# A change to a kernel

A Trainium2 kernel in raw Bass. Each change is traced through the code before it is run; then its result is given, and at the end why.

## The inputs

From the reference program:

~~~python
D_MODEL = 1024
BATCH = 1
SEQ = 512
DEPTH = 2
GRID_W = 64
CTX_LEN = 256
N_MIXERS = 2
N_FNET_LAYERS = (DEPTH + 1) // 2
N_RWKV_LAYERS = DEPTH // 2
N_VRES_LAYERS = N_RWKV_LAYERS - 1
FNET_GROUPS = 4
FNET_GROUP_DIM = D_MODEL // FNET_GROUPS
HEAD_SIZE = 64
N_HEADS = D_MODEL // HEAD_SIZE
D_DECAY_LORA = 64
D_AAA_LORA = 64
D_MV_LORA = 32
D_GATE_LORA = 128
N_DIRS = 2
N_EXPERTS = 16
D_EXPERT = 1024
CAPACITY_FACTOR = 2
NORM_EPS = 1e-6
LNX_EPS = 64e-5
HEAD_DIM = 64
N_GROUP_HEADS = 4
GROUP_WIDTH = N_GROUP_HEADS * HEAD_DIM
MIX_WIDTH = 4 * GROUP_WIDTH
MLA_Q_RANK = 256
MLA_KV_RANK = 128
MLA_NOPE = 64
MLA_ROPE = 32
MLA_V = 64
SWA_KV_HEADS = 2
SWA_WINDOW = 128
IDX_HEADS = 8
IDX_DIM = 32
DSA_TOPK = 256
FOX_HEADS = 4
D_FF = 4 * D_MODEL
ROPE_THETA = 10000.0
Q_BLOCK = 128
EPS = 1e-6
IN_WIDTH = sum(IN_SPLITS)
_drawn_inputs = setup_inputs
def setup_inputs(seed=0):
    out = dict(first_inputs(seed))
    for name, value in second_inputs(seed + 1).items():
        if name != "x":
            out[name + "_2"] = value
    return out
def setup_inputs(seed=0):
    import zlib
    import numpy as np
    out = dict(_drawn_inputs(seed))
    spreads = {}
    factors = {'ada_b': 3.033,
     'fnet_bo': 7.535,
     'rw_w1': 3.38,
     'rw_w2': 3.361,
     'rw_lnx_b': 8.0,
     'mla_q_norm_2': 8.0,
     'mla_kv_norm_2': 5.794,
     'swa_sinks_2': 8.0,
     'fox_b_f_2': 3.88}
    for name, (base, spread) in spreads.items():
        noise = np.random.default_rng([zlib.crc32(name.encode()), seed]).standard_normal(out[name].shape)
        drawn = base * np.exp(spread * noise) if base else spread * noise
        out[name] = __import__('jax').numpy.asarray(drawn.astype(out[name].dtype))
    for name, factor in factors.items():
        out[name] = (out[name] * factor).astype(out[name].dtype)
    return out
~~~

## The kernel

This version passes the check below. Parts that the changes do not touch are left out, as marked.

~~~python
import concourse.bass as bass
from concourse import mybir
from contextlib import ExitStack, contextmanager
import itertools
import math
import numpy as np
D = 1024
KT = D // 128
NX, NC = 512, 256
NE = 16
CAPX, CAPC = 2 * NX // NE, 2 * NC // NE
FILL = CAPX + CAPC
# ... lines 13 to 20 left out
HEADS = 4
# ... lines 22 to 27 left out
for _name, _w in [("c", 16), ("ada_b", 96), ("norm_g", 32), ("fnet_bo", 8), ("final_g", 8), ("mix", 48),
                  ("rwp", 81), ("router", 256), ("layer2", 54), ("final2", 8)]:
    VEC[_name] = (_n, _n + _w)
# ... lines 31 to 34 left out
for _name, _w in [("ident", 128), ("ones", 128), ("headones", 128), ("iota_row", CAPX), ("rows", 6),
                  ("chunk", 780), ("level", 12 * CH), ("strict", 2 * CH), ("incl", 2 * CH),
                   ("eye2", CH)]:
    TAB1[_name] = (_n, _n + _w)
# ... lines 39 to 42 left out
for _name, _w in [("cos64", 512), ("sin64", 512), ("cos32", 512), ("sin32", 512), ("rot64", 128), ("rot32", 128),
                  ("causal", 512), ("hide", 256), ("hidden", 512), ("upto", 512)]:
    TAB2[_name] = (_n, _n + _w)
# ... lines 46 to 49 left out
for _name, _w in [("C", 2 * 129), ("S", 2 * 128), ("cx", 2 * 257), ("cc", 129), ("sx", 2 * 255), ("sc", 127), ("alt", 386), ("w128", 1024)]:
    FN[_name] = (_n, _n + _w)
    _n += _w
assert _n <= 4096
PER = {
    "expert_ctx": dict(slab=12, fed=1),
    "expert": dict(slab=6, more=6, fed=1),
# ... lines 57 to 62 left out
for _d in range(2):
    _a = 1 - _d
    _zs = iter([("z", _a, _j) for _j in range(1, NCH)])
# ... lines 66 to 68 left out
    RK_PE += [("L", _d, _l, _g) for _l in range(LOOPED) for _g in range(2)]
# ... lines 70 to 75 left out
    _zs = iter([("z", _a, _j) for _j in range(1, NCH - 1)])
# ... lines 77 to 85 left out
    LV_DVE += [("T", _d, 0, _b) for _b in range(3)] + [("T", _d, _l, _g) for _l in range(1, LEVELS + 1) for _g in range(2)]
    LV_ACT += [("mv", _d, 2)] + [("HT", _d, _l, _g) for _l in range(1, LEVELS) for _g in range(2)]
    LV_POOL += [("ni", _d, _b) for _b in range(3)]
# ... lines 89 to 92 left out
for _name in RK_PE:
    _k, _rest = _name[0], _name[1:]
    if _k == "pre":
        RK_READ[_name] = {(1, 0)[_rest[1]]: [("act", (("pw", "pwc")[_rest[1]], _rest[0]))],
                          (5, 2)[_rest[1]]: [("act", (("pa", "pac")[_rest[1]], _rest[0]))]}
    elif _k == "z":
        RK_READ[_name] = {6: [("dve", _name)]} if _rest[1] < 11 else {}
        if _rest[1] == GC:
            RK_READ[_name][7] = [("dve", ("yf", _rest[0]))]
    elif _k == "kv":
        RK_READ[_name] = {(3, 0, 3)[_rest[1]]: [("dve", ("bc",) + _rest)]}
        if _rest[1]:
            RK_READ[_name][(None, 2, 4)[_rest[1]]] = [("dve", ("y",) + _rest)]
    elif _k in ("bc", "y"):
        RK_READ[_name] = {}
    elif _k == "sb":
        RK_READ[_name] = {_b: [("act", ("nt",) + _rest), ("act", ("ba",) + _rest)] for _b in (4, 5)}
    elif _k == "sk":
        RK_READ[_name] = {_b: [("dve", ("kt",) + _rest)] for _b in (0, 1)}
    elif _k == "L":
        _d, _l, _g = _rest
        RK_READ[_name] = {4 * _g + _b: [("lvd", ("T", _d, _l + 1, _g))] if _b < 2 else [("lva", ("HT", _d, _l + 1, _g))] for _b in range(4)}
    elif _k == "HT":
        RK_READ[_name] = {(2, 0)[_rest[2]] + _b: [("lvd", ("T", _rest[0], LEVELS, _rest[2]))] for _b in range(2)}
    else:
        _by = {"mean": ("dve", ("cen",)), "gate": ("dve", ("res",)), "x0": ("lvd", ("T", _rest[0], 0, _rest[-1]) if _k == "x0" else ())}
        _by.update({"mv": ("lva", _name)} if _rest[-1:] == (2,) else {})
        _by.update({_q: ("dve", _name) for _q in ("ar", "bonus")})
        RK_READ[_name] = {RK_BANK[_k][_rest[-1] if _rest else 0]: [_by.get(_k, ("act", _name))]}
RK_FREE, _last = {}, {}
for _before in (1, 0):
    for _name in RK_PE:
        RK_FREE[_name] = {_b: [(_e, _s, _was - _before) for _e, _s in _steps] for _b in RK_READ[_name] if _b in _last
                          for _was, _steps in [_last[_b]]}
        for _b, _steps in RK_READ[_name].items():
            _last[_b] = (_before, _steps)
def rk_count(order, p, name):
    return p * len(order) + (len(order) + place_in(order, name))
def lv_count(order, p, name):
    return p * len(order) + place_in(order, name) + LV_FIRST * (order is LV_ACT)
VARIANTS = ("mla", "swa", "fox", "dsa")
ATTENTION = [(_v, _i) for _v in VARIANTS for _i in range(NX // 128)]
AT_PE, AT_DVE, AT_ACT = [], [], []
def _index(i, half):
    return [("ix", i, h) for h in range(4 * half, 4 * half + 4)]
AT_PE += [("vtb", 0), ("vtb", 1), ("x", "cqi0"), ("x", "cqi1"), ("rot", "cqi0"), ("x", "cki"), ("rot", "cqi1"), ("x", "acq0"),
          ("rot", "cki"), ("x", "acq1")] + _index(1, 0) + [("x", "ackv")] + _index(1, 1) + [("x", "akr"), ("ss", 0), ("ss", 1)]
AT_PE += _index(2, 0) + [("x", "bk")] + _index(2, 1) + [("rot", "akr"), ("x", "bq0"), ("rot", "bk")] + _index(3, 0)
AT_PE += [("uq", _j) for _j in range(6)] + [("va", 0), ("va", 1), ("rot", "bq0"), ("x", "bq1")] + _index(3, 1) + [("rot", "qr0")]
AT_PE += [("vta", 0), ("rot", "qr1"), ("rot", "bq1"), ("vta", 1), ("fg", 0), ("fg", 1), ("vta", 2), ("fg", 2), ("fg", 3), ("vta", 3)]
AT_PE += [("x", "cq0"), ("x", "cq1"), ("rot", "cq0"), ("x", "ck0"), ("rot", "cq1"), ("x", "ck1"), ("rot", "ck0"), ("x", "dq0"),
          ("rot", "ck1"), ("x", "dq1"), ("x", "dk0"), ("x", "dk1")]
AT_PE += [("L", 0, _h) for _h in range(HEADS)]
AT_ACT += [("vtb", 0), ("vtb", 1), ("lfe",), ("x", "acq0"), ("lfl",), ("x", "acq1")] + _index(1, 0) + [("x", "ackv")] + _index(1, 1)
AT_ACT += [("root",)] + _index(2, 0) + _index(2, 1) + _index(3, 0) + [("uq", 0), ("uq", 1), ("uq", 4), ("uq", 5), ("va", 0), ("va", 1)]
AT_ACT += _index(3, 1) + [("vta", 0), ("vta", 1), ("fg", 0), ("fg", 1), ("vta", 2), ("fg", 2), ("fg", 3), ("vta", 3)]
AT_ACT += [("x", "dq0"), ("x", "dq1"), ("x", "dk0"), ("x", "dk1")] + [("exp", 0, _h) for _h in range(HEADS)]
AT_DVE += [("u", "cqi0"), ("u", "cqi1"), ("lf", 0), ("r", "cqi0"), ("u", "cki"), ("r", "cqi1"), ("lf", 1), ("r", "cki"), ("lf", 2)]
AT_DVE += _index(1, 0) + _index(1, 1) + [("u", "akr")] + _index(2, 0) + [("u", "bk")] + _index(2, 1) + [("r", "akr"), ("nrm",)]
AT_DVE += [("u", "bq0"), ("r", "bk")] + _index(3, 0) + [("u", "qr0"), ("u", "qr1"), ("r", "bq0"), ("u", "bq1")] + _index(3, 1)
AT_DVE += [("r", "qr0"), ("r", "qr1"), ("r", "bq1"), ("keep", 1), ("keep", 2), ("u", "cq0"), ("u", "cq1"), ("r", "cq0")]
AT_DVE += [("u", "ck0"), ("r", "cq1"), ("u", "ck1"), ("r", "ck0"), ("r", "ck1"), ("keep", 3)] + [("red", 0, _h) for _h in range(HEADS)]
for _u in range(len(ATTENTION)):
    _more = _u + 1 < len(ATTENTION)
    AT_PE += [("T", _u, 0), ("T", _u, 1)] + [("L", _u + 1, 0), ("L", _u + 1, 1)] * _more
    AT_PE += [("T", _u, 2), ("T", _u, 3)] + [("L", _u + 1, 2), ("L", _u + 1, 3)] * _more + [("R", _u), ("A", _u)]
    AT_ACT += [("pt", _u, _h) for _h in range(HEADS)] + [("exp", _u + 1, 0), ("exp", _u + 1, 1)] * _more + [("rb", _u)]
    AT_ACT += [("exp", _u + 1, 2), ("exp", _u + 1, 3)] * _more
    AT_DVE += [("rs", _u)] + [("red", _u + 1, _h) for _h in range(HEADS)] * _more + [("ev", _u)]
TURNED = ["cqi0", "cqi1", "cki", "akr", "bk", "bq0", "qr0", "qr1", "bq1", "cq0", "cq1", "ck0", "ck1"]
AT_BANK, AT_FREE = {}, {}
# ... lines 164 to 170 stand in the diff
    if _name in (("uq", 2), ("uq", 3)):
        _by = ("dve", "u", TURNED[4 + _name[1]])
# ... lines 173 to 178 stand in the diff
    def __init__(self, order):
        self.order, self.last = order, 0
    def next(self, *name):
        at = place_in(self.order, name)
        n, self.last = at - self.last, at
        assert n > 0, name
        return n
    def one(self, *name):
        n = self.next(*name)
        assert n == 1, name
        return n
    def rest(self):
        n, self.last = len(self.order) - self.last, 0
        return n
class Tally:
    def __init__(self):
        self.n = 0
        self.loops = []
    def at(self, more=0):
        v = self.n + more
        for i, per in self.loops:
            v = i * per + v
        return v
# ... lines 202 to 234 left out
class Side:
    def __init__(self, eng, K):
        self.eng, self.K = eng, K
        self.t = {k: Tally() for k in ("slab", "filled", "fed", "asked", "answered", "nd", "na", "np", "more")}
        self.bank, self.width = 0, 8
# ... lines 240 to 247 left out
        self.bank = 0
# ... lines 249 to 256 left out
    def source(self):
        return "more" if self.doubled and (self.t["slab"].n + self.t["more"].n) % (2 * RING) >= RING else "slab"
    def slot(self):
        name = self.source()
        return self.t[name].n % RING + (RING if name == "more" else 0)
# ... lines 262 to 272 left out
    def loop(self, name, turns):
        first = {k: t.n for k, t in self.t.items()}
        with self.eng.Fori(0, turns) as i:
            for k, t in self.t.items():
                t.loops.append((i, PER.get(name, {}).get(k, 0)))
            yield i
            for k, t in self.t.items():
                t.loops.pop()
                got = t.n - first[k]
                if got and got != PER.get(name, {}).get(k, 0):
                    self.K.wrong.add((name, k, got))
                if got:
                    t.n = first[k] + PER.get(name, {}).get(k, 0) * turns
def build(nc, slabs_d, vecs_d, tabs1_d, tabs2_d, aux_d, lora_d, x_d, ctx_d, out_d, kv_d):
    f32 = mybir.dt.float32
    ALU = mybir.AluOpType
    ACT = mybir.ActivationFunctionType
    AX = mybir.AxisListType.X
    stack = ExitStack()
    with stack:
        def sb(name, shape):
            return stack.enter_context(nc.sbuf_tensor(name, shape, f32))
        def sem(name):
            return stack.enter_context(nc.semaphore(name))
        ring = [sb(f"ring{s}", [128, KT, HALF]) for s in range(RING)]
        resx, resc = sb("resx", [128, KT, NX]), sb("resc", [128, KT, NC])
        hx, hc = sb("hx", [128, KT, NX]), sb("hc", [128, KT, NC])
        vecs, tabs1 = sb("vecs_sb", [128, NVEC]), sb("tabs1_sb", [128, NTAB1])
        mod = sb("mod", [128, 2, 6, KT, 2])
        mods = mod[:, :, :, :, :].rearrange("p l j k c -> p (l j k) c")
        cell = sb("cell", [1, 1])[:, :]
        tiny = sb("tiny", [128, 1])[:, :]
# ... lines 305 to 310 stand in the diff
        kv_staged, kv_stored, k_loaded, v_loaded, g_loaded = (sem(n) for n in ("kv_staged", "kv_stored", "k_loaded", "v_loaded", "g_loaded"))
        ex_filled, ex_drained, ex_drained_act = (sem(n) for n in ("ex_filled", "ex_drained", "ex_drained_act"))
        norm_dve, norm_act, norm_pe, norm_pool = (sem(n) for n in ("norm_dve", "norm_act", "norm_pe", "norm_pool"))
        final_squared, gain_squared, final_added, final_summed = (sem(n) for n in ("final_squared", "gain_squared", "final_added", "final_summed"))
        squares_added, early_added = sem("squares_added"), sem("early_added")
        late_summed, late_copied, late_turned, late_placed, late_ready = (sem(n) for n in ("late_summed", "late_copied", "late_turned", "late_placed", "late_ready"))
        mix_filled, mix_drained = sem("mix_filled"), sem("mix_drained")
        ff_pe, ff_act, ff_drained, ff_made, ff_pool, ff_turned = (sem(n) for n in ("ff_pe", "ff_act", "ff_drained", "ff_made", "ff_pool", "ff_turned"))
        tok_filled, tok_drained, rows_stored = (sem(n) for n in ("tok_filled", "tok_drained", "rows_stored"))
        scattered, rows_back, act_steps = (sem(n) for n in ("scattered", "rows_back", "act_steps"))
        index_summed, index_ready, gathered, pool_steps = (sem(n) for n in ("index_summed", "index_ready", "gathered", "pool_steps"))
        slab_used, filled, drained, fed, mix_used = (sem(n) for n in ("slab_used", "filled", "drained", "fed", "mix_used"))
        asked, answered, tables_loaded, aux_loaded, stored = (sem(n) for n in ("asked", "answered", "tables_loaded", "aux_loaded", "stored"))
        class K:
            wrong = set()
            banks = P
        def vec(name):
            return vecs[:, VEC[name][0]:VEC[name][1]]
        def tab(name):
            return tabs1[:, TAB1[name][0]:TAB1[name][1]]
        def cut(whole, at, *shape):
            n = math.prod(shape)
            v = whole[:, at:at + n]
            if len(shape) == 2:
# ... lines 335 to 500 left out
        S, o = cut(work, o, HEADS, NX), o + HEADS * NX
        PT, o = cut(work, o, HEADS, NX), o + HEADS * NX
# ... lines 503 to 540 left out
        cumk = rcf.rearrange("p (h n) -> p h n", h=HEADS)
# ... lines 542 to 544 left out
        lf, o = cut(hcf, o, 4, HEADS), o + 16
        le, o = cut(hcf, o, 4, HEADS), o + 16
        sink, o = cut(hcf, o, HEADS), o + HEADS
        small, t8 = cut(hcf, o, 2), cut(hcf, o + 8, 8)
        o += 16
        lows, sums, esink = ([cut(hcf, o + at + HEADS * j, HEADS) for j in range(2)] for at in (0, 8, 16))
        rstd2, final_inv, final_root = (PT[:, j, :] for j in range(3))
        OT = hx
        VARIANTS_OUT = ("mla", "swa", "dsa", "fox")
        def span(v, i):
            return (128 * max(0, i - 1) if v == "swa" else 0), 128 * (i + 1)
        TURN = {"cqi0": (Fm, 10, 32, None), "cqi1": (Fm, 11, 32, None), "cki": (Fm, 17, 32, None), "akr": (Fm, 16, 32, None),
                "bk": (Fm, 5, 64, None), "bq0": (Fm, 3, 64, -64 ** -0.5), "bq1": (Fm, 4, 64, -64 ** -0.5),
                "qr0": (QR, 0, 32, -96 ** -0.5), "qr1": (QR, 1, 32, -96 ** -0.5), "cq0": (Fm, 6, 64, -64 ** -0.5),
                "cq1": (Fm, 7, 64, -64 ** -0.5), "ck0": (Fm, 8, 64, None), "ck1": (Fm, 9, 64, None)}
        PLAIN = {"acq0": 0, "acq1": 1, "ackv": 2, "dq0": 12, "dq1": 13, "dk0": 14, "dk1": 15}
        def rows_of(h):
            return slice(64 * (h % 2), 64 * (h % 2) + 64)
        def factors(v, h):
            return {"mla": [(QN[:, h // 2, :], KN[:, h // 2, :]), (QR[:, h // 2, :], Fm[:, 16, :])],
                    "swa": [(Fm[:, 3 + h // 2, :], Fm[:, 5, :])], "dsa": [(Fm[:, 6 + h // 2, :], Fm[:, 8 + h // 2, :])],
                    "fox": [(Fm[:, 12 + h // 2, :], Fm[:, 14 + h // 2, :])]}[v]
        def values(v, h):
            return {"mla": (VA, 64 * h), "swa": (VT, 64 * (h % 2)), "dsa": (VT, 128 + 64 * h), "fox": (VT, 384 + 64 * h)}[v]
        def at_done(engine, l, *name):
# ... lines 570 to 576 stand in the diff
            per = {c: len(order[c]) if isinstance(order, dict) else len(order) for c in (True, False)}
            names = order[l == 0] if isinstance(order, dict) else order
            return i * per[l == 0] + (first + (NE // 2 * per[True] if l else 0) + place_in(names, name))
        def ex_pe(l, i, name):
            return ex_count(EX_PE, l, i, name)
        def ex_dve(l, i, name):
            return ex_count(EX_DVE, l, i, name, len(EX_DVE[True]))
        def ex_act(l, i, name):
            return ex_count(EX_ACT, l, i, name)
        def ex_bank(l, name):
            return P[EX_BANK[l == 0][name][0]]
        MIX = {"w": 1, "a": 4, "g": 5, "k": 2, "v": 3, "r": 0}
        LORA = [(0, NC, NX, "w"), (1, 0, NC, "w"), (2, NC, NX, "a"), (3, 0, NC, "a"), (4, NC, NX, "g")]
        WIDE = [(what, half) for what in "kvr" for half in range(2)]
        def wide(what, half):
            if what == "r":
                return [(((2, 3, 0, 1), (6, 7, 2, 3))[half][m4], m4, NC, NX) for m4 in range(4)]
            return [(2 * m4 + q, m4, at, n) for m4 in range(4) for q, (at, n) in enumerate(((NC, NX), (0, NC)))]
        DECAY = -math.exp(-0.5)
        CHUNKED = "p (c n) -> p c n"
        def rk_done(engine, p, *name):
            order = {"pe": RK_PE, "dve": RK_DVE, "act": RK_ACT, "pool": RK_POOL}[engine]
            return {"pe": rk_pe, "dve": rk_dve, "act": rk_act, "pool": rk_pool}[engine], rk_count(order, p, name)
# ... lines 600 to 608 left out
        def score_banks(name):
            b = {"sb": 4, "sk": 0}[name]
            return PB[:, b:b + 2, :].rearrange("p x n -> p (x n)")
        def factor_copies(name, kind):
            b, at = {"sb": 4, "sk": 0}[name], {"key": 128, "a": 384}[kind]
            return PB[:, b:b + 2, at:at + 128].rearrange("p x (c n) -> p x c n", c=2)
        PAIRED = "p (q i) n -> p q i n"
        def level_banks(kind, g):
            b = {"H": (0, 4), "HT": (2, 6), "last": (2, 0)}[kind][g]
            return PB[:, b:b + 2, 0:3 * CH].rearrange("p x (i n) -> p x i n", i=3)
# ... lines 619 to 711 left out
        def _(pe):
# ... lines 713 to 876 left out
            def moe(l, ctx):
# ... lines 878 to 948 left out
                def experts(i, by_dma=False):
# ... lines 950 to 984 left out
                    def turned(h):
                        bx = bank(f"T{h}x")
                        for q in range(4):
                            m = pe.transpose(bx[:, q * 128:(q + 1) * 128], hidx[:, q * 128:(q + 1) * 128], ident)
                        if ctx:
                            bcx = bank(f"T{h}c")
# ... lines 991 to 1124 left out
            def banks(p, *name, after=()):
# ... lines 1126 to 1128 left out
                for engine in ("dve", "act", "pool"):
                    order = {"dve": RK_DVE, "act": RK_ACT, "pool": RK_POOL}[engine]
                    last = max(((-step[1], place_in(order, step[2:])) for step in list(after) + freed if step[0] == engine), default=None)
                    if last:
                        pe.wait_ge(*rk_done(engine, p + last[0], *order[last[1] - 1]))
                for engine, order in (("lvd", LV_DVE), ("lva", LV_ACT), ("lvp", LV_POOL)):
                    last = max(((-step[1], place_in(order, step[2:])) for step in list(after) + freed if step[0] == engine), default=None)
# ... lines 1136 to 1141 left out
            def turned_inverse(p, d, b):
                out, = banks(p, "x0", d, b, after=[("lvp", 0, "ni", d, b)])
                other, = banks(p, "mv", d, b, after=[("act", 1, "vt", 1), ("dve", 1 - d, "mt", d, b)])
# ... lines 1145 to 1165 left out
            def key_sums(p, h):
                at, n = ((0, NC), (NC, NX))[h]
                out, = banks(p, "kn", h, after=[("act", 0, "kq"), *[("act", 0, "pac", 0)] * (p < 0)])
# ... lines 1169 to 1171 left out
            def head_sums(p, name, x, engine, step):
                out, = banks(p, name, after=[(engine, 0) + step])
                mm(out[:, :], headones, x, 0, 1).then_inc(rk_pe, rk.next(name))
            def gate_product(p):
                pe.wait_ge(g_loaded, p * 16 + 16)
                out, = banks(p, "gate", after=[("act", 0, "var")])
# ... lines 1178 to 1182 left out
            def looped_levels(p, d):
                ts, hs = lv_count(LV_DVE, p, ("T", d, 0, 0)), lv_count(LV_ACT, p, ("HT", d, 1, 0))
                banks(p, "L", d, 0, 0)
# ... lines 1186 to 1192 left out
                for l in range(LOOPED):
                    for g in range(2):
                        rk.one("L", d, l, g)
            def last_level(p, d, g):
                banks(p, "HT", d, LOOPED, g, after=[("lvd", 0, "T", d, LOOPED, g), ("lva", 0, "HT", d, LOOPED, g)])
                level_products(level_banks("last", g), TL, NT[d], g).then_inc(rk_pe, rk.one("HT", d, LOOPED, g))
            def chain(p, d, j):
                c = CHAIN[d][j]
                out = banks(p, "z", d, j, after=[("dve", d, "zi", d) if j == 1 else ("dve", 0, "z", d, j - 1)]
# ... lines 1202 to 1207 left out
            def scores(p, d, b, between=None):
                banks(p, "sb", d, b, after=[("pool", 0, "dec", d, b), ("dve", 0, "ara", d)])
# ... lines 1210 to 1232 left out
            def inverse_times(p, d, b):
                out, = banks(p, "wu", d, b, after=[("lvd", 0, "T", d, LEVELS, int(b > 0)), ("lva" if b == 2 else "act", 0, "mv", d, b)])
# ... lines 1235 to 1242 left out
            def chunk_products(p, d, b, beside=None):
                out, = banks(p, "ar", d, b, after=[("act", 0, "wu", d, b)] + [("pool", 0, "qm", d, b)] * (b > 0))
# ... lines 1245 to 1367 left out
            me.first_bank()
            me.width = 7
            dense_summed([(Rx[:, 1:KT + 1, :], NX)], [(sqx3, P[7], NX)], 2)
            me.width = 8
            moe(1, False)
            for n, k in enumerate((0, 2, 4, 6, 7)):
                if k < 6:
                    pe.wait_ge(final_added, n + 1)
                else:
                    pe.wait_ge(final_squared, k + 1)
                m = mm(P[0][:, :], ones, sq2[:, k, :], n, 5)
            m.then_inc(norm_pe, me.add("np"))
            for n, k in enumerate((0, 2, 4, 6)):
                pe.wait_ge(final_added, n + 4)
                m = mm(P[7][:, :], ones, sq_gain[:, k, :], n, 4)
            m.then_inc(final_summed, 1)
            kept_warm(P[1], 2)
            me.t["np"].n += 1
            me.t["na"].n += 2 * KT + 1
            me.t["nd"].n += 2 * KT
            def at_ready(l, *name, after=()):
                for engine, order in (("dve", AT_DVE), ("act", AT_ACT)):
                    last = max((place_in(order, step[1:]) for step in list(after) + AT_FREE.get(name, []) if step[0] == engine), default=0)
# ... lines 1391 to 1397 stand in the diff
            with me.loop("layer", 2) as l:
                ak = Steps(AT_PE)
                def product(name, w, c0):
                    out = at_ready(l, "x", name)
                    for k in range(KT):
                        m = mm(out[:, :], w[:, k, c0:c0 + 128], hx[:, k, :], k, KT)
                    m.then_inc(at_pe, ak.one("x", name))
                def by_token(out, w, c0, n, tt):
                    for k in range(KT):
                        m = mm(out, hx[:, k, tt * 128:(tt + 1) * 128], w[:, k, c0:c0 + n], k, KT)
                    return m
                def rotated(name):
                    out = at_ready(l, "rot", name, after=[("dve", "u", name)])
                    mm(out[:, :], tab2(f"rot{TURN[name][2]}"), sines[TURNED.index(name) % 3], 0, 1).then_inc(at_pe, ak.one("rot", name))
                def index_scores(i, half):
                    n = 128 * (i + 1)
                    for h in range(4 * half, 4 * half + 4):
                        out = at_ready(l, "ix", i, h, after=[("dve", "r", "cki")])
                        rows = slice(32 * (h % 4), 32 * (h % 4) + 32)
                        mm(out[:, 0:n], Fm[rows, 10 + h // 4, 128 * i:128 * i + 128], Fm[rows, 17, 0:n], 0, 1).then_inc(at_pe, ak.one("ix", i, h))
                def low_rank(j):
                    out = at_ready(l, "uq", j, after=[("dve", "nrm")])
                    if j < 4:
                        for k in range(2):
                            m = mm(out[:, :], uq[:, k, j * 128:(j + 1) * 128], Fm[:, k, :], k, 2)
                    else:
                        m = mm(out[:, :], ukv[:, (j - 4) * 128:(j - 3) * 128], Fm[:, 2, :], 0, 1)
                    m.then_inc(at_pe, ak.one("uq", j))
                def forgets(h):
                    out = at_ready(l, "fg", h, after=[("dve", "lf", 2)])
# ... lines 1428 to 1430 left out
                def logits(u, pair):
                    v, i = ATTENTION[u]
                    k0, k1 = span(v, i)
                    n = k1 - k0
                    outs = [at_ready(l, "L", u, h) for h in pair]
                    parts = len(factors(v, 0))
                    for part in range(parts):
                        for out, h in zip(outs, pair):
                            q, key = factors(v, h)[part]
                            m = pe.matmul(out[:, 0:n], q[rows_of(h), 128 * i:128 * i + 128], key[rows_of(h), k0:k1], start=(part == 0), stop=(part == parts - 1 and v != "fox"))
                            if part == parts - 1 and v != "fox":
                                m.then_inc(at_pe, ak.one("L", u, h))
                    if v == "fox":
                        for out, h in zip(outs, pair):
                            pe.matmul(out[:, n - 128:n], ident, tab2("hidden")[:, 384:512], start=False, stop=True).then_inc(at_pe, ak.one("L", u, h))
                def turned(u, h):
                    v, i = ATTENTION[u]
                    k0, k1 = span(v, i)
                    out = at_ready(l, "T", u, h, after=[("act", "exp", u, h)])
                    for a in range(0, k1 - k0, 128):
                        m = pe.transpose(out[:, a:a + 128], S[:, h, a:a + 128], ident)
                    m.then_inc(at_pe, ak.one("T", u, h))
                def times_values(u, pair):
# ... lines 1454 to 1456 left out
                    out = at_ready(l, "A", u, after=[("act", "pt", u, h) for h in pair])
# ... lines 1458 to 1464 left out
                def roots_spread(u):
                    out = at_ready(l, "R", u, after=[("dve", "rs", u)])
                    for h in range(HEADS):
                        m = mm(head_place(out, h), sums[u % 2][:, h:h + 1].to_broadcast([128, 64]), ident, 0, 1)
                    m.then_inc(at_pe, ak.one("R", u))
# ... lines 1470 to 1476 left out
                for j in range(2):
                    out = at_ready(l, "vtb", j)
# ... lines 1479 to 1496 left out
                product("akr", w, 0)
                for j, tiles in enumerate(((0, 1), (2,))):
                    out = at_ready(l, "ss", j, after=[("act", "x", "ackv")])
# ... lines 1500 to 1505 left out
                rotated("akr")
# ... lines 1507 to 1510 left out
                uq = aux[:, 0:1024].rearrange("p (k n) -> p k n", k=2)
# ... lines 1512 to 1514 left out
                for j in range(2):
                    out = at_ready(l, "va", j)
# ... lines 1517 to 1524 left out
                w = at_slab()
                for tt in range(4):
                    out = at_ready(l, "vta", tt)
                    by_token(out[:, :], w, 0, 512, tt).then_inc(at_pe, ak.one("vta", tt))
                    if tt == 0:
                        rotated("qr1")
                        rotated("bq1")
                    elif tt == 1:
                        forgets(0)
                        forgets(1)
                    elif tt == 2:
                        forgets(2)
                        forgets(3)
                pe.drain().then_inc(slab_used, 1)
                w = at_slab()
                product("cq0", w, 0)
                product("cq1", w, 128)
                rotated("cq0")
                product("ck0", w, 256)
                rotated("cq1")
                product("ck1", w, 384)
                pe.drain().then_inc(slab_used, 1)
                rotated("ck0")
                w = at_slab()
                product("dq0", w, 0)
                rotated("ck1")
                product("dq1", w, 128)
                product("dk0", w, 256)
                product("dk1", w, 384)
                pe.drain().then_inc(slab_used, 1)
                at_ready(l, after=[("act", "x", "dk1"), ("dve", "r", "ck1")])
                logits(0, (0, 1))
                logits(0, (2, 3))
                for u in range(len(ATTENTION)):
                    more = u + 1 < len(ATTENTION)
                    turned(u, 0)
                    turned(u, 1)
                    if more:
                        logits(u + 1, (0, 1))
                    turned(u, 2)
                    turned(u, 3)
                    if more:
                        logits(u + 1, (2, 3))
                    roots_spread(u)
                    times_values(u, (0, 1))
                    times_values(u, (2, 3)).then_inc(at_pe, ak.one("A", u))
                assert ak.rest() == 0
                pe.wait_ge(*at_done("dve", l, "ev", len(ATTENTION) - 1))
                me.first_bank()
                me.width = 7
                dense_summed([(OT, NX)], [(sq2, P[7], NX)], l * 2 + 3)
                me.width = 8
                me.t["na"].n += 1
                me.t["nd"].n += 2 * KT
                pe.wait_ge(drained, me.first_bank())
                def block_of(n, a, sums, b, ready=None, turned=None, made=None, last=True):
                    def term(name, left, right, each=None):
                        count = left.shape[1]
                        for k in range(count):
                            if each:
                                each(k)
                            m = mm(ff_result(n, name), left[:, k, :], right[:, k, :], k, count)
                            if name == "p3" and k == 0 and last:
                                m.then_inc(slab_used, 1)
                        return m
                    def summed(step):
                        pe.wait_ge(ff_pool, l * (4 * FF) + (4 * n + step))
                        if turned:
                            pe.wait_ge(ff_turned, l * 4 + step)
                    if n >= 2:
                        pe.wait_ge(ff_drained, l * FF + (n - 1))
# ... lines 1596 to 1634 left out
        def _(act):
# ... lines 1636 to 1684 left out
            def moe(l, ctx):
# ... lines 1686 to 1707 left out
                def experts(i, by_dma=False):
# ... lines 1709 to 1714 left out
                    def turned(h):
                        act.wait_ge(ex_filled, ex_pe(l, i, f"T{h}"))
                        if ctx:
# ... lines 1718 to 1724 left out
                            act.activation(hidTc[:, 4 * h:4 * h + 4, :].rearrange("p (a c) n -> p c a n", a=2),
                                           ex_bank(l, f"T{h}c")[:, 0:256].rearrange("p (c a n) -> p c a n", c=2, a=2), ACT.Copy)
                        act.activation(hidTx[:, 4 * h:4 * h + 4, :], ex_bank(l, f"T{h}x")[:, :].rearrange("p (q n) -> p q n", q=4),
# ... lines 1728 to 1765 left out
            def copied(p, dst, src, *name, scale=1.0):
                act.wait_ge(*rk_done("pe", p, *({"nt": "sb", "ba": "sb"}.get(name[0], name[0]),) + name[1:]))
# ... lines 1768 to 1834 left out
            def level_copies(p, d, l):
                for g in range(2):
                    act.wait_ge(*rk_done("pe", p, "L", d, l - 1, g))
# ... lines 1838 to 1946 left out
            with me.loop("layer", 2) as l:
# ... lines 1948 to 1951 left out
                ak = Steps(AT_ACT)
# ... lines 1953 to 1970 left out
                def exponentials(u, pair):
                    v, i = ATTENTION[u]
                    n = span(v, i)[1] - span(v, i)[0]
                    for h in pair:
                        low = lows[u % 2][:, h:h + 1]
                        act.wait_ge(*at_done("dve", l, "red", u, h))
                        if v == "swa":
                            act.activation(esink[u % 2][:, h:h + 1], pv[:, 19 + h:20 + h], ACT.Exp, bias=low)
                        act.activation(S[:, h, 0:n], at_bank("L", u, h)[:, 0:n], ACT.Exp, bias=low, scale=-1.0, accum_out=sums[u % 2][:, h:h + 1])
                        act.drain().then_inc(at_act, ak.one("exp", u, h))
                def weights_back(u, h):
# ... lines 1982 to 1984 left out
                    act.wait_ge(*at_done("pe", l, "T", u, h))
                    act.activation(copied_to, at_bank("T", u, h)[:, 0:n], ACT.Copy).then_inc(at_act, ak.one("pt", u, h))
                def roots_back(u):
                    act.wait_ge(*at_done("pe", l, "R", u))
                    if u > 0:
                        act.wait_ge(*at_done("dve", l, "ev", u - 1))
                    act.activation(spread, at_bank("R", u)[:, 0:256], ACT.Copy).then_inc(at_act, ak.one("rb", u))
# ... lines 1992 to 2000 left out
                squared("ackv")
                relu_of(1, 1)
                act.wait_ge(*at_done("pe", l, "ss", 1))
                act.activation(S[:, 0, :], at_bank("ss", 0)[:, :], ACT.Ln, bias=small[:, 0:1], scale=1.0 / 256)
                act.activation(S[:, 1, :], at_bank("ss", 1)[:, :], ACT.Ln, bias=small[:, 0:1], scale=1.0 / 128)
                act.drain()
                act.activation(S[:, 0:2, :], S[:, 0:2, :], ACT.Exp, scale=-0.5).then_inc(at_act, ak.one("root"))
                relu_of(2, 0)
                relu_of(2, 1)
                relu_of(3, 0)
                for j in range(2):
                    copied(QN[:, j, :], at_bank("uq", j)[:, :], "uq", j, scale=-96 ** -0.5)
                for j in range(2):
                    copied(KN[:, j, :], at_bank("uq", 4 + j)[:, :], "uq", 4 + j)
                for j in range(2):
                    token_rows(VA, "va", j, 256)
                relu_of(3, 1)
                for tt in range(2):
                    copied(VT[:, tt, 0:512], at_bank("vta", tt)[:, :], "vta", tt)
                copied(cumk[:, 0, :], at_bank("fg", 0)[:, :], "fg", 0)
                copied(cumk[:, 1, :], at_bank("fg", 1)[:, :], "fg", 1)
                copied(VT[:, 2, 0:512], at_bank("vta", 2)[:, :], "vta", 2)
                copied(cumk[:, 2, :], at_bank("fg", 2)[:, :], "fg", 2)
                copied(cumk[:, 3, :], at_bank("fg", 3)[:, :], "fg", 3)
                copied(VT[:, 3, 0:512], at_bank("vta", 3)[:, :], "vta", 3)
                for name, scale in (("dq0", -64 ** -0.5), ("dq1", -64 ** -0.5), ("dk0", 1.0), ("dk1", 1.0)):
                    copied(Fm[:, PLAIN[name], :], at_bank("x", name)[:, :], "x", name, scale=scale)
                exponentials(0, range(HEADS))
                for u in range(len(ATTENTION)):
                    more = u + 1 < len(ATTENTION)
                    for h in range(HEADS):
                        weights_back(u, h)
                    if more:
                        exponentials(u + 1, (0, 1))
                    roots_back(u)
                    if more:
                        exponentials(u + 1, (2, 3))
                assert ak.rest() == 0
                tile_squares([(resx, sq2)])
                root(rstd3, [(P[7], NX)])
                me.t["nd"].n += KT
                for n in range(FF):
                    if n > FF - 4:
                        for k in (2 * (n - FF + 3), 2 * (n - FF + 3) + 1):
                            tile_square(k, [(resx, hx)])
                    act.wait_ge(ff_pe, l * FF + (n + 1))
                    if n:
                        act.wait_ge(ff_drained, l * FF + n)
                    act.activation(keep1, ff_result(n, "p1"), ACT.Copy).then_inc(ff_act, 1)
                    act.activation(keep4, ff_result(n, "p4"), ACT.Copy).then_inc(ff_act, 1)
                for k in (KT - 2, KT - 1):
                    tile_square(k, [(resx, hx)])
            root(rstd2, [(P[7], NX)])
            for k in range(KT):
                act.wait_ge(norm_dve, me.next("nd"))
                act.dma_start(out_d[128 * k:128 * k + 128, :], hx[:, k, :]).then_inc(stored, 16)
            act.wait_ge(stored, 16 * KT)
        @block.vector
        def _(v):
            me = Side(v, K)
            t = me.t
            def pass_on():
                v.memset(cell, 0.0)
# ... lines 2064 to 2368 left out
            def step_of(p, d, l, g):
                v.wait_ge(*rk_done("pe", p, "L", d, l - 1, g))
# ... lines 2371 to 2588 left out
            with me.loop("layer", 2) as l:
# ... lines 2590 to 2599 left out
                def joined(name):
                    dst, j, d, scale = TURN[name]
                    v.wait_ge(*at_done("pe", l, "rot", name))
                    v.tensor_tensor(dst[:, j, :], dst[:, j, :], at_bank("rot", name)[:, :], ALU.add).then_inc(at_dve, ak.one("r", name))
# ... lines 2604 to 2621 left out
                def lowest(u, h):
# ... lines 2623 to 2625 left out
                    v.wait_ge(*at_done("pe", l, "L", u, h))
# ... lines 2627 to 2635 left out
                    bank = at_bank("L", u, h)[:, 0:n]
# ... lines 2637 to 2642 left out
                def roots_of(u):
                    v.wait_ge(*at_done("act", l, "exp", u, HEADS - 1))
# ... lines 2645 to 2648 left out
                def rows_out(u):
                    va, i = ATTENTION[u]
                    j = 2 * VARIANTS_OUT.index(va)
                    v.wait_ge(*at_done("pe", l, "A", u))
                    v.wait_ge(*at_done("act", l, "rb", u))
                    v.tensor_tensor(OT[:, j:j + 2, 128 * i:128 * i + 128], at_bank("A", u)[:, 0:256].rearrange("p (a n) -> p a n", a=2),
# ... lines 2655 to 2681 left out
                taken("akr", ("x", "akr"))
# ... lines 2683 to 2686 left out
                joined("akr")
# ... lines 2688 to 2694 left out
                taken("qr0", ("uq", 2))
                taken("qr1", ("uq", 3))
# ... lines 2697 to 2702 left out
                joined("qr1")
# ... lines 2704 to 2717 left out
                taken("ck1", ("x", "ck1"))
                joined("ck0")
                rounds(3, 3)
                joined("ck1")
                rounds(3, 3)
                hidden(3)
                for h in range(HEADS):
                    lowest(0, h)
                for u in range(len(ATTENTION)):
                    roots_of(u)
                    for h in range(HEADS):
# ... lines 2729 to 2978 left out
def shape_tables():
# ... lines 2980 to 3001 left out
    for d in (64, 32):
# ... lines 3003 to 3006 left out
        rot = np.zeros((128, 128))
        for r in range(128):
            if r % d < half:
                rot[r + half, r] = -1.0
            else:
                rot[r - half, r] = 1.0
        t2[f"rot{d}"] = rot
# ... lines 3014 to 3031 left out
    for name, T, at in (("x", 512, 0), ("c", 256, 257)):
        half = T // 2
        r = 1.0 / math.sqrt(T * 256)
        weight = np.where(np.arange(half) == 0, r, 2 * r)[:, None]
        put("c" + name, np.cos(angles(np.arange(half), np.arange(half + 1), T)) * weight, half + 1)
        put("s" + name, -np.sin(angles(np.arange(1, half), np.arange(1, half), T)) * 2 * r, half - 1)
        first[int(name == "c"), FN["alt"][0] + at:FN["alt"][0] + at + half + 1] = r * (-1.0) ** np.arange(half + 1)
    return pack(t1, TAB1), pack(t2, TAB2), first.astype(f)
def lay_out(i):
# ... lines 3041 to 3091 left out
    (acq, ackv, akr, bq, bk, bv, cq, ck, cv, cqi, cki, cw, dq, dk, dv, df) = cols
    swap = np.concatenate([np.arange(64 * h, 64 * h + 64) for h in (0, 2, 1, 3)])
    order = np.concatenate([dv[128:], cw, df, cqi, np.zeros(116, int), np.tile(cki, 4), acq, ackv, np.tile(akr, 4), bk, bq[swap],
# ... lines 3095 to 3117 left out
    def tiles(v):
        return v.reshape(-1, 128).T
# ... lines 3120 to 3134 left out
    return {"slabs": slabs, "vecs": vecs, "tabs1": tabs1, "tabs2": tabs2, "aux": aux, "lora": lora,
            "xT": np.ascontiguousarray(g["x"][0].T), "ctxT": np.ascontiguousarray(g["ctx"][0].T)}
def kernel(**inputs):
# ... lines 3138 to 3148 left out
    return _np.ascontiguousarray(r.results[0]["outT"].T)[None]
~~~

## The check

Each version is built for the chip and then run in the instruction-level simulator with its race detector on. The run must end, and the outputs must be finite and agree with the reference within bounds. A version can fail by a data race, a semaphore race, a deadlock, NaN or inf, wrong values, a read of memory that it has not written, or a refusal by the build. The simulator fills memory that was never written with NaN and refuses most reads of bytes that still belong to an earlier tile.

## Change 1, to the kernel above

~~~diff
--- before.py
+++ after.py
@@ -164,7 +164,7 @@
 _read = {}
 for _j, _name in enumerate(AT_PE):
     _k = _name[0]
-    _b = {"L": _name[-1], "T": 4 + _name[-1] % 2 if _k == "T" else 0, "A": 6, "R": 7}.get(_k, _j % 8)
+    _b = {"L": _name[-1], "T": (4, 5, 7)[(HEADS * _name[1] + _name[-1]) % 3] if _k == "T" else 0, "A": 6, "R": 8}.get(_k, _j % 8)
     _by = {"L": ("act", "exp"), "T": ("act", "pt"), "A": ("dve", "ev"), "R": ("act", "rb"), "rot": ("dve", "r")}.get(_k, ("act", _k)) + _name[1:]
     if _k == "x" and _name[1] in TURNED:
         _by = ("dve", "u") + _name[1:]
@@ -173,6 +173,8 @@
     if _k == "ss":
         _by = ("act", "root")
     AT_BANK[_name] = _b
+    if _name == ("R", 0):
+        _read[8] = _read[6]
     AT_FREE[_name] = [_read[_b]] if _b in _read else []
     _read[_b] = _by
 class Steps:
@@ -305,6 +307,7 @@
         work = sb("work", [128, WORK])
         PB = stack.enter_context(nc.psum_tensor("bank", [128, 8, 512], f32))
         P = [PB[:, i, :] for i in range(8)]
+        AT_PLACE = P + [PB[:, 6, 256:512]]
         slab_loaded = [sem(f"slab_loaded{s}") for s in range(2 * RING)]
         at_pe, at_dve, at_act, pe_steps, dve_steps = (sem(n) for n in ("at_pe", "at_dve", "at_act", "pe_steps", "dve_steps"))
         rk_pe, rk_dve, rk_act, rk_pool = (sem(n) for n in ("rk_pe", "rk_dve", "rk_act", "rk_pool"))
@@ -570,7 +573,7 @@
             order, count = {"pe": (AT_PE, at_pe), "dve": (AT_DVE, at_dve), "act": (AT_ACT, at_act)}[engine]
             return count, l * len(order) + place_in(order, name)
         def at_bank(*name):
-            return P[AT_BANK[name]]
+            return AT_PLACE[AT_BANK[name]]
         CHAIN = [tuple(range(NCH)), (3, 2, 1, 0) + tuple(range(NCH - 1, 3, -1))]
         BATCHES = [slice(GC * b, GC * b + GC) for b in range(3)]
         def ex_count(order, l, i, name, first=0):
@@ -1391,7 +1394,7 @@
                     if last:
                         pe.wait_ge(*at_done(engine, l, *order[last - 1]))
                 pe.sem_inc(pe_steps)
-                return P[AT_BANK[name]] if name in AT_BANK else None
+                return AT_PLACE[AT_BANK[name]] if name in AT_BANK else None
             def at_slab():
                 pe.wait_ge(slab_loaded[me.slot()], me.landed())
                 return me.next_slab()
~~~

### Trace

1. The hunks in order.
 - `_b`: T leaves banks 4 and 5 for `(4, 5, 7)[(HEADS*u+h) % 3]`; R leaves bank 7 for index 8.
 - `if _name == ("R", 0)`: seeds `_read[8]` from `_read[6]`.
 - `AT_PLACE`: the eight banks plus `PB[:, 6, 256:512]`, the upper half of bank 6.
 - `at_bank`: indexes `AT_PLACE`.
 - `at_ready`: returns from `AT_PLACE`.

2. T's banks by hand. Unit 0 gives 4, 5, 7, 4; unit 1 gives 5, 7, 4, 5; unit 15 (60 to 63) gives 4, 5, 7, 4. T(0,3) reuses bank 4 and gets `AT_FREE` = act pt(0,0). T(1,0) reuses bank 5 after pt(0,1), and T(1,1) reuses bank 7 after pt(0,2). T(0,2) waits for whichever reader `_read[7]` last held among the projections. Each reader is recorded per bank, so reuse is ordered.

3. Could T now deadlock? ACT issues pt(u,0) to pt(u,3) in order. T(u,3) needs pt(u,0), whose own wait names only T(u,0), issued before it on PE. The other reuses reach back three transposes as well. There is no cycle; this closes.

4. Shapes. ACT reads `at_bank("R", u)[:, 0:256]`, which fits the new 256-column view and starts at byte 1024 of the bank. The body of `head_place` is left out, but the 256 columns read back are what R must fill. DVE reads `at_bank("A", u)[:, 0:256]`, the lower half. R and A therefore touch different bytes of one bank.

5. Does R(u) overwrite or collide with DVE's read of A(u-1)? `AT_FREE[("R",u)]` is act rb(u-1) for u>0, which does not name ev(u-1). However, R waits on `after=[("dve", "rs", u)]`, and `AT_DVE` places ev(u-1) before rs(u). The DVE count for rs(u) includes ev(u-1), so that read is over. For u=0 the seed supplies the previous reader of bank 6. Ordered.

6. Do the written-bits suffer? R uses `mm(..., 0, 1)`, one complete product per head. PE writes land in issue order: R(u), A(u), later R(u+1). A's first matmul may clear R's bits over the bank, but the Trainium skill's PSUM page says only bits are cleared, not data, and R adds nothing later. No partial sum of A is open when R runs. The values survive.

7. What orders A(u)'s PE writes with ACT's rb(u) read? PE issues `roots_spread(u)` and then `times_values(u, (0, 1))`. A waits on `after=[("act", "pt", u, h) for h in pair]` and on `AT_FREE[("A",u)]`, which is dve ev(u-1) from `_read[6]`. R records its reader under index 8, so `_read[6]` never names rb(u).

8. The ACT side for u=0: pt(0,0..3), exp(1,0), exp(1,1), then `roots_back`, which waits on pe R(0) only. A(0)'s two pairs need pt(0,0..3), all before rb(0). The printed waits let A(0) run before, during or after rb(0). At u=7, rb(7) also waits for ev(6), and A(7) needs ev(6) too; both become free without ordering each other. At u=15 no exponentials stand between pt(15,3) and rb(15), so the two are released almost together.

9. Is this overlap legal because the columns differ? PE writes bank 6 columns 0:256 while ACT reads columns 256:512 across all partitions, hence the same bank and the same quadrants. The Trainium skill's PSUM page states that a TensorE write and a ScalarE read on one bank and quadrant collide even at disjoint columns, and that the hardware does not arbitrate. Before the change R stood in bank 7, so the pair was on separate banks. The finding stands: an unordered PSUM bank conflict.

10. Layer end. PE waits for ev(15), which waits for rb(15), which follows all pt on ACT. P[7], reused by `dense_summed`, is thus free of the last T(15,2). This closes.

11. Weighing. T's rotation, the view's size, R against ev, and the written-bits hold. The one fault is A(u) against rb(u) in bank 6, unordered in all 16 units of both layers. Bytes are disjoint, so values would be right under a byte-only detector; whether the check judges by bank is the remaining doubt. The forecast is a bank conflict reported as a race.

Verdict before the run: it fails with a data race (chance of passing: 35 in 100).

### Result

The version failed with a data race.

~~~text
PsumBankConflict: PSUM bank conflict (core 0): Activation READ(bank) and the earlier PE WRITE(bank) both use PSUM bank 6, partitions 0-31, and nothing orders them: the earlier instruction is PE instruction #15106 and engine Activation is only synchronized with PE instructions through #15103.
Prior Instruction I-12676 :  PE Matmult out=[dt.float32@bank_set+3200:[[4096, 64], [1, 128]]] in=[dt.float32@work_set+23088:[[25344, 128], [1, 128]], dt.float32@work_set+19120:[[25344, 128], [1, 64]]] start_tensor_calc=True stop_tensor_calc=True tile_size=(128, 64) tile_position=(0, 0) 
Current Instruction I-17559 : ACT Activation wait:S[at_pe]>=R[Activation_tmp_17556] out=[dt.float32@tabs1_sb_set+1606:[[2322, 128], [1, 256]]] in=[dt.float32@bank_set+3328:[[4096, 128], [1, 256]], 0, 1, 0] func=ActivationFunctionType.Copy  update:S[at_act]++1
~~~

## Trying a fix

Steps 7 to 9 found it. The PE write at 3200 (6*512 + 128) lies in A's half of bank 6; the Activation read at 3328 (6*512 + 256) is rb's. PE #15106 lies beyond #15103, the last ordered. A(u) must wait for rb(u).

~~~diff
--- before.py
+++ after.py
@@ -1458,5 +1458,5 @@
                     k0, k1 = span(v, i)
                     nk = (k1 - k0) // 128
-                    out = at_ready(l, "A", u, after=[("act", "pt", u, h) for h in pair])
+                    out = at_ready(l, "A", u, after=[("act", "rb", u)] + [("act", "pt", u, h) for h in pair])
                     for kk in range(nk):
                         for h in pair:
~~~

Both calls of times_values now wait for rb(u), whose count also covers every pt(u,h). The new risk is a deadlock, but rb(u) needs only R(u), ev(u-1) and exp(u+1,0) and exp(u+1,1); their logits precede R(u) on PE. R(u+1) waits for rs(u+1), after ev(u). No semaphore count changes. A fault hidden behind the first, in left-out lines, is the remaining doubt. Chance of passing: 90 in 100.

The patched version passed the check.

The run confirms that the added wait orders A(u) behind rb(u), a cure that keeps R in bank 6; it was not run on a chip. The overlap of A(u) with rb(u) is given up. "must wait" is too strong: rb(u) waiting for A(u) would also separate them. "needs only R(u)" is false: the four pt(u,h) also precede rb(u) in `AT_ACT`. The table's index 8 is another place to mend.

## Why change 1 failed

The Trainium skill's PSUM page decides by bank and quadrant, not columns; before the change R's own bank 7 kept the pair apart. With `"A": 6, "R": 8`, `AT_FREE` misses the shared bank. The fault could show on a chip too: that page reports a collision error and wrong reads for a TensorE write overlapping a ScalarE read, even at disjoint columns (not run for this kernel).

The trace in hindsight. The forecast was right, by the true cause. Step 7 decided it, finding that `_read[6]` never names rb(u); step 9 supplied the bank rule. Both hold. Recounted: transposes in 4, 5, 7, 4 for units 0 and 15 and 5, 7, 4, 5 for unit 1, and 16 units per layer, all hold. Step 7's ev(u-1) applies from unit 1 on; unit 0 takes an earlier projection's reader. Step 4 rested on the left-out body of `head_place`, as it says, and steps 7 and 8 on `times_values`, partly left out; step 8 limits itself to the printed waits, while step 7 does not mark this. The first result settles step 11's doubt: the checker judges by bank. The patched version passed with T's rotation and R's half-bank place unchanged. Values under a byte-only detector were not run.

To carry over. When two PSUM results share a bank and a quadrant, check that each engine's access to one is ordered, in either direction, against another engine's access to the other, even at disjoint columns. A table of each bank's last reader gives that order if it keys both results by the physical bank; otherwise something else has to give it, such as an explicit wait or, for R(0) here, the seed `_read[8] = _read[6]`.
